# Row broadcasts by transpose, and a new order of the shift copy and weight splits around the residual steps

A Trainium2 kernel in raw Bass, reviewed for correctness before it was run.

## The reference

~~~python
import math
import jax, jax.numpy as jnp
from jax import lax
import numpy as np
D_MODEL = 1024
BATCH = 1
SEQ = 1024
DEPTH = 2
SSM_HEADS = 16
SSM_HEAD_DIM = 64
SSM_INNER = SSM_HEADS * SSM_HEAD_DIM
SSM_GROUPS = 2
SSM_STATE = 128
SSM_CONV = 5
SSM_CHUNK = 128
SSM_XBC = SSM_INNER + 2 * SSM_GROUPS * SSM_STATE
POOL_WIDTH = D_MODEL
POOL_WINDOWS = (2, 4, 8, 16)
POOL_GROUP = POOL_WIDTH // len(POOL_WINDOWS)
EVEN_IN = SSM_INNER + SSM_XBC + 2 * SSM_HEADS + POOL_WIDTH
EVEN_MIX = SSM_INNER + POOL_WIDTH
ATT_HEADS = 8
ATT_HEAD_DIM = 64
ATT_BLOCK = 128
REL_BUCKETS = 32
REL_MAX_DIST = 128
FF = 2816
FF_CONV = 3
EPS = 1e-6
N_EVEN = (DEPTH + 1) // 2
N_ODD = DEPTH // 2
kernel_name = 'hybrid_ssd_pool_diffattn_encoder'
def rmsnorm(x, g):
    xf = x.astype(jnp.float32)
    y = xf * lax.rsqrt(jnp.mean(xf * xf, axis=-1, keepdims=True) + EPS)
    return (y * g.astype(jnp.float32)).astype(x.dtype)
def dwconv(x, w, b):
    width = w.shape[0]
    y = lax.conv_general_dilated(
        x, w[:, None, :].astype(x.dtype), window_strides=(1,),
        padding=[(width // 2, width // 2)],
        dimension_numbers=('NWC', 'WIO', 'NWC'),
        feature_group_count=x.shape[-1])
    return y + b.astype(x.dtype)
def segsum_exp(a):
    cs = jnp.cumsum(a, axis=-1)
    diff = cs[..., :, None] - cs[..., None, :]
    t = a.shape[-1]
    mask = jnp.tril(jnp.ones((t, t), dtype=bool))
    return jnp.exp(jnp.where(mask, diff, -jnp.inf))
def ssd_scan(x, dt, A, Bm, Cm):
    b, l, h, p = x.shape
    g, n = Bm.shape[-2:]
    r = h // g
    L = SSM_CHUNK
    c = l // L
    xd = (x * dt[..., None]).reshape(b, c, L, g, r, p)
    Bc = Bm.reshape(b, c, L, g, n)
    Cc = Cm.reshape(b, c, L, g, n)
    a = (dt * A).reshape(b, c, L, g, r).transpose(0, 3, 4, 1, 2)
    a_cs = jnp.cumsum(a, axis=-1)
    Lmat = segsum_exp(a)
    y_diag = jnp.einsum('bclgn,bcsgn,bgrcls,bcsgrp->bclgrp', Cc, Bc, Lmat, xd)
    decay_states = jnp.exp(a_cs[..., -1:] - a_cs)
    states = jnp.einsum('bclgn,bgrcl,bclgrp->bcgrpn', Bc, decay_states, xd)
    states = jnp.concatenate([jnp.zeros_like(states[:, :1]), states], axis=1)
    decay_chunk = segsum_exp(jnp.pad(a_cs[..., -1], ((0, 0), (0, 0), (0, 0), (1, 0))))
    states = jnp.einsum('bgrzc,bcgrpn->bzgrpn', decay_chunk, states)[:, :-1]
    y_off = jnp.einsum('bclgn,bcgrpn,bgrcl->bclgrp', Cc, states, jnp.exp(a_cs))
    return (y_diag + y_off).reshape(b, l, h, p)
def multiscale_pool(u):
    bsz, s, _ = u.shape
    cs = jnp.pad(jnp.cumsum(u.astype(jnp.float32), axis=1), ((0, 0), (1, 0), (0, 0)))
    pos = jnp.arange(s)
    outs = []
    for gi, w in enumerate(POOL_WINDOWS):
        lo = jnp.clip(pos - w // 2, 0, s)
        hi = jnp.clip(pos - w // 2 + w, 0, s)
        seg = cs[:, :, gi * POOL_GROUP:(gi + 1) * POOL_GROUP]
        cnt = (hi - lo).astype(jnp.float32)
        outs.append((seg[:, hi] - seg[:, lo]) / cnt[None, :, None])
    mean = jnp.concatenate(outs, axis=-1)
    return (mean - u.astype(jnp.float32)).astype(u.dtype)
def even_mixer(h, w_in, conv_w, conv_b, dt_bias, a_log, d_skip, ssm_norm, pool_w, pool_scale, w_out):
    bsz, s, _ = h.shape
    proj = h @ w_in
    z, xbc, dt_raw, u = jnp.split(
        proj, [SSM_INNER, SSM_INNER + SSM_XBC, SSM_INNER + SSM_XBC + 2 * SSM_HEADS], axis=-1)
    xbc = jax.nn.silu(dwconv(xbc, conv_w, conv_b))
    xs, Bm, Cm = jnp.split(xbc, [SSM_INNER, SSM_INNER + SSM_GROUPS * SSM_STATE], axis=-1)
    xs = xs.astype(jnp.float32).reshape(bsz, s, SSM_HEADS, SSM_HEAD_DIM)
    Bm = Bm.astype(jnp.float32).reshape(bsz, s, SSM_GROUPS, SSM_STATE)
    Cm = Cm.astype(jnp.float32).reshape(bsz, s, SSM_GROUPS, SSM_STATE)
    dt = jax.nn.softplus(dt_raw.astype(jnp.float32) + dt_bias.astype(jnp.float32).reshape(-1))
    dt_f, dt_b = dt[..., :SSM_HEADS], dt[..., SSM_HEADS:]
    A = -jnp.exp(a_log.astype(jnp.float32))
    flip = lambda t: jnp.flip(t, axis=1)
    y_f = ssd_scan(xs, dt_f, A[0], Bm, Cm)
    y_b = flip(ssd_scan(flip(xs), flip(dt_b), A[1], flip(Bm), flip(Cm)))
    y = y_f + y_b + xs * d_skip.astype(jnp.float32)[:, None]
    y = y.reshape(bsz, s, SSM_INNER)
    y = rmsnorm(y * jax.nn.silu(z.astype(jnp.float32)), ssm_norm).astype(h.dtype)
    pg = multiscale_pool(u).reshape(bsz, s, len(POOL_WINDOWS), POOL_GROUP)
    yp = jnp.einsum('bsgc,gcd->bsgd', pg, pool_w).reshape(bsz, s, POOL_WIDTH) * pool_scale
    return jnp.concatenate([y, yp.astype(h.dtype)], axis=-1) @ w_out
def t5_bucket(rel):
    half = REL_BUCKETS // 2
    max_exact = half // 2
    ret = (rel > 0).astype(jnp.int32) * half
    n = jnp.abs(rel)
    nf = jnp.maximum(n, 1).astype(jnp.float32)
    large = max_exact + (jnp.log(nf / max_exact) / math.log(REL_MAX_DIST / max_exact)
                         * (half - max_exact)).astype(jnp.int32)
    large = jnp.minimum(large, half - 1)
    return ret + jnp.where(n < max_exact, n, large)
def odd_mixer(h, w_qkv, lam_q1, lam_k1, lam_q2, lam_k2, subln, w_o, rel_table, layer_idx):
    bsz, s, _ = h.shape
    H, dh = ATT_HEADS, ATT_HEAD_DIM
    q, k, v = jnp.split(h @ w_qkv, 3, axis=-1)
    q = q.reshape(bsz, s, H, 2, dh)
    k = k.reshape(bsz, s, H, 2, dh)
    v = v.reshape(bsz, s, H, 2 * dh)
    lam_init = 0.8 - 0.6 * math.exp(-0.3 * layer_idx)
    f32 = jnp.float32
    lam = (jnp.exp(jnp.sum(lam_q1.astype(f32) * lam_k1.astype(f32)))
           - jnp.exp(jnp.sum(lam_q2.astype(f32) * lam_k2.astype(f32))) + lam_init)
    nblk = s // ATT_BLOCK
    qb = jnp.moveaxis(q.reshape(bsz, nblk, ATT_BLOCK, H, 2, dh), 1, 0)
    kpos = jnp.arange(s)
    scale = dh ** -0.5
    def block(args):
        qi, i = args
        qpos = i * ATT_BLOCK + jnp.arange(ATT_BLOCK)
        bias = rel_table[t5_bucket(kpos[None, :] - qpos[:, None])]
        bias = bias.transpose(2, 0, 1).astype(f32)
        sc = jnp.einsum('bqhmd,bkhmd->bhmqk', qi, k).astype(f32) * scale + bias[None, :, None]
        p = jax.nn.softmax(sc, axis=-1)
        a = p[:, :, 0] - lam * p[:, :, 1]
        return jnp.einsum('bhqk,bkhe->bqhe', a.astype(v.dtype), v)
    o = lax.map(block, (qb, jnp.arange(nblk)))
    o = jnp.moveaxis(o, 0, 1).reshape(bsz, s, H, 2 * dh)
    o = rmsnorm(o, subln) * (1.0 - lam_init)
    return o.reshape(bsz, s, H * 2 * dh) @ w_o
def conv_glu(h, w_up, conv_w, conv_b, w_down):
    gate, val = jnp.split(h @ w_up, 2, axis=-1)
    gate = dwconv(gate, conv_w, conv_b)
    return (jax.nn.silu(gate) * val) @ w_down
def setup_inputs(seed: int = 0) -> dict:
    key = jax.random.key(seed)
    ks = iter(jax.random.split(key, 40))
    nrm = lambda shape, sc: jax.random.normal(next(ks), shape, jnp.float32) * sc
    D = D_MODEL
    x = nrm((BATCH, SEQ, D), 1.0)
    c = nrm((BATCH, D), 1.0)
    norm_g = 1.0 + nrm((DEPTH, 4, D), 0.05)
    w_ada = nrm((DEPTH, D, 6 * D), 0.5 * D ** -0.5)
    b_ada = nrm((DEPTH, 6 * D), 0.02)
    e_w_in = nrm((N_EVEN, D, EVEN_IN), D ** -0.5)
    e_conv_w = nrm((N_EVEN, SSM_CONV, SSM_XBC), SSM_CONV ** -0.5)
    e_conv_b = nrm((N_EVEN, SSM_XBC), 0.02)
    dt0 = jnp.exp(jax.random.uniform(next(ks), (N_EVEN, 2, SSM_HEADS), jnp.float32,
                                     math.log(1e-3), math.log(1e-1)))
    e_dt_bias = dt0 + jnp.log(-jnp.expm1(-dt0))
    e_a_log = jnp.log(jax.random.uniform(next(ks), (N_EVEN, 2, SSM_HEADS), jnp.float32, 1.0, 16.0))
    e_d_skip = 1.0 + nrm((N_EVEN, SSM_HEADS), 0.1)
    e_ssm_norm = 1.0 + nrm((N_EVEN, SSM_INNER), 0.05)
    e_pool_w = nrm((N_EVEN, len(POOL_WINDOWS), POOL_GROUP, POOL_GROUP), POOL_GROUP ** -0.5)
    e_pool_scale = 1.0 + nrm((N_EVEN, POOL_WIDTH), 0.1)
    e_w_out = nrm((N_EVEN, EVEN_MIX, D), EVEN_MIX ** -0.5)
    o_w_qkv = nrm((N_ODD, D, 3 * D), D ** -0.5)
    o_lam_q1 = nrm((N_ODD, ATT_HEAD_DIM), 0.1)
    o_lam_k1 = nrm((N_ODD, ATT_HEAD_DIM), 0.1)
    o_lam_q2 = nrm((N_ODD, ATT_HEAD_DIM), 0.1)
    o_lam_k2 = nrm((N_ODD, ATT_HEAD_DIM), 0.1)
    o_subln = 1.0 + nrm((N_ODD, 2 * ATT_HEAD_DIM), 0.05)
    o_w_o = nrm((N_ODD, D, D), D ** -0.5)
    rel_table = nrm((REL_BUCKETS, ATT_HEADS), 0.5)
    f_w_up = nrm((DEPTH, D, 2 * FF), D ** -0.5)
    f_conv_w = nrm((DEPTH, FF_CONV, FF), FF_CONV ** -0.5)
    f_conv_b = nrm((DEPTH, FF), 0.02)
    f_w_down = nrm((DEPTH, FF, D), FF ** -0.5)
    return {'x': x, 'c': c, 'norm_g': norm_g, 'w_ada': w_ada, 'b_ada': b_ada,
            'e_w_in': e_w_in, 'e_conv_w': e_conv_w, 'e_conv_b': e_conv_b,
            'e_dt_bias': e_dt_bias, 'e_a_log': e_a_log, 'e_d_skip': e_d_skip,
            'e_ssm_norm': e_ssm_norm, 'e_pool_w': e_pool_w, 'e_pool_scale': e_pool_scale,
            'e_w_out': e_w_out, 'o_w_qkv': o_w_qkv, 'o_lam_q1': o_lam_q1, 'o_lam_k1': o_lam_k1,
            'o_lam_q2': o_lam_q2, 'o_lam_k2': o_lam_k2, 'o_subln': o_subln, 'o_w_o': o_w_o,
            'rel_table': rel_table, 'f_w_up': f_w_up, 'f_conv_w': f_conv_w,
            'f_conv_b': f_conv_b, 'f_w_down': f_w_down}
def reference(x, c, norm_g, w_ada, b_ada, e_w_in, e_conv_w, e_conv_b, e_dt_bias, e_a_log,
              e_d_skip, e_ssm_norm, e_pool_w, e_pool_scale, e_w_out, o_w_qkv, o_lam_q1,
              o_lam_k1, o_lam_q2, o_lam_k2, o_subln, o_w_o, rel_table, f_w_up, f_conv_w,
              f_conv_b, f_w_down):
    cs = jax.nn.silu(c)
    for i in range(DEPTH):
        mod = (cs @ w_ada[i] + b_ada[i])[:, None, :]
        shift1, scale1, gate1, shift2, scale2, gate2 = jnp.split(mod, 6, axis=-1)
        hm = rmsnorm(x, norm_g[i, 0]) * (1.0 + scale1) + shift1
        if i % 2 == 0:
            e = i // 2
            out = even_mixer(hm, e_w_in[e], e_conv_w[e], e_conv_b[e], e_dt_bias[e], e_a_log[e],
                             e_d_skip[e], e_ssm_norm[e], e_pool_w[e], e_pool_scale[e], e_w_out[e])
        else:
            o = i // 2
            out = odd_mixer(hm, o_w_qkv[o], o_lam_q1[o], o_lam_k1[o], o_lam_q2[o], o_lam_k2[o],
                            o_subln[o], o_w_o[o], rel_table, i)
        x = x + gate1 * rmsnorm(out, norm_g[i, 1])
        hf = rmsnorm(x, norm_g[i, 2]) * (1.0 + scale2) + shift2
        x = x + gate2 * rmsnorm(conv_glu(hf, f_w_up[i], f_conv_w[i], f_conv_b[i], f_w_down[i]),
                                norm_g[i, 3])
    return x
_drawn_inputs = setup_inputs
def setup_inputs(seed=0):
    import zlib
    import numpy as np
    out = dict(_drawn_inputs(seed))
    spreads = {}
    factors = {'e_conv_b': 7.799,
     'e_d_skip': 6.274,
     'e_ssm_norm': 4.872,
     'o_lam_q2': 3.059,
     'o_subln': 3.936,
     'f_conv_b': 7.906}
    for name, (base, spread) in spreads.items():
        noise = np.random.default_rng([zlib.crc32(name.encode()), seed]).standard_normal(out[name].shape)
        drawn = base * np.exp(spread * noise) if base else spread * noise
        out[name] = __import__('jax').numpy.asarray(drawn.astype(out[name].dtype))
    for name, factor in factors.items():
        out[name] = (out[name] * factor).astype(out[name].dtype)
    return out
~~~

## The kernel before

This version passed the check below.

Parts that the change does not touch are left out, as marked.

~~~python
from contextlib import ExitStack
import numpy as np
import concourse.bass as bass
from concourse import mybir
P = 128
SEQ = 1024
D = 1024
KT = D // P
CH = SEQ // P
HALF = 512
SSM_HEADS, SSM_HEAD_DIM, SSM_GROUPS, SSM_STATE = 16, 64, 2, 128
HPG = SSM_HEADS // SSM_GROUPS
SSM_XBC = 1024 + 2 * SSM_GROUPS * SSM_STATE
POOL_WINDOWS = (2, 4, 8, 16)
ATT_HEADS, ATT_DH = 8, 64
FF = 2816
EPS = 1e-6
LAM_INIT = 0.8 - 0.6 * float(np.exp(-0.3))
MASKED = -float(2 ** 100)
STRIP = 2048 - P
F32 = mybir.dt.float32
F32R = mybir.dt.float32r
ALU = mybir.AluOpType
ACT = mybir.ActivationFunctionType
ds = bass.ds
P_BADA, P_C, P_SSMN, P_PSC, P_SUBLN = 0, 96, 104, 112, 120
P_NG, P_CW = 0, 64
P_FCW, P_FCB, P_CB = 0, 66, 110
U_DT, U_U, U_XS, U_Z = 0, 1, 9, 21
U_OUTB, U_OUTA = 29, 37
U_FFN0, U_ATT, U_WO, U_FFN1 = 45, 53, 77, 85
PAIR_LAG = 2
ADA_START, ADA_XS, ADA_Z, ADA_END = 8, 24, 34, 48
ADA_PE, ADA_DVE = (0, 1, 2, 4), (3, 5, 6, 7)
ADA_IN_XS = (1, 1, 1, 1, 1, 0, 1, 1, 1, 1, 1, 0)
def build(nc, io, out):
    ctx = ExitStack()
    with ctx:
        base = (nc.sbuf_base + 31) // 32 * 32
        KB = 1024
        def at(name, kb, shape, dt=F32):
            return nc.alloc_sbuf_tensor_at(name, shape, dt, offset=base + int(kb * KB))
        def sem(name):
            return ctx.enter_context(nc.semaphore(name))
        X = at("x_res", 0, [P, KT, SEQ])
# ... lines 46 to 51 left out
        AR = 120
# ... lines 53 to 55 left out
        O = at("mix_out", AR + 49, [P, KT, SEQ])
# ... lines 57 to 64 left out
        CPW = 1028
        cp = at("conv_in", AR + 64, [P, 2, CPW])
        ca = at("conv_acc", AR + 72.25, [P, 2, SEQ])
        UPW = 1040
# ... lines 69 to 75 left out
        MS = AR + 82
        ident = at("ident", MS, [P, P])
        ones = at("ones", MS + 0.5, [P, P])
        par = at("params", MS + 1, [P, 4, P])
# ... lines 80 to 82 left out
        std = at("std", MS + 3.6875, [P, 8])
        rs = at("rstd", MS + 3.75, [P, 8])
        eps = at("eps", MS + 3.8125, [P, 8])
        lamv = at("lam_v", MS + 3.875, [P, 8])
        ada_r = [at("ada_part0", AR + 80.25, [P, 256]), at("ada_part1", MS + 4.25, [P, 256])]
        nlam = at("neg_lam", MS + 3.9375, [P, 8])
        NR = ADA_END - ADA_START
        pick = at("pick_row", MS + 5.25, [P, 2 * NR - 1])
        SHIFTS = ((0, 3), (1, 0), (1, 3))
# ... lines 92 to 94 left out
        pG = ctx.enter_context(nc.psum_tensor("psum_gemm", [P, 2, 1024], F32))
        pM = ctx.enter_context(nc.psum_tensor("psum_misc", [P, 2, 1024], F32))
        def scratch(name, shape):
            return nc.dram_tensor(name, shape, F32, kind="Internal").ap()
# ... lines 99 to 108 left out
        X_OUT, X_BACK = 32, 48
# ... lines 110 to 128 left out
        s_resV = sem("residual_added")
        s_hf, s_pair, s_wf = sem("unnormed_done"), sem("first_pair_step"), sem("w_first_loaded")
        s_raw = sem("unnormed_copied")
        s_small = sem("dve_steps_done")
        AT_FIRST, AT_KQ = (15, 23), 19
# ... lines 134 to 149 left out
        def split_hi(act, u0, i=0):
# ... lines 151 to 154 left out
            act.activation(w_hi[:, s], w_raw[:, s], ACT.Copy).then_inc(s_hi, 1)
        def split_lo(dve, u0, i=0):
            s = u0 % 2
            dve.wait_ge(s_hi, u0 + 1 + 2 * i)
# ... lines 159 to 174 left out
        KIND = "xOOXOXOXO"
# ... lines 176 to 178 left out
        LO_POOL = 5
        def o_squares_act(act, e, ready):
            for k in range(KT):
                ready(k)
                if k >= 3:
                    act.wait_ge(s_addV, add_v[e] + k - 2)
                act.activation(sq[:, k % 2] if k else sq_sum[:], O[:, k], ACT.Square).then_inc(s_sq, 1)
        def o_square_dve(dve, e, k):
            dve.wait_ge(s_sq, KT * e + k + 1)
            if k >= 2:
                dve.wait_ge(s_addV, add_v[e] + k - 1)
            dve.tensor_tensor(sq_sum[:], sq_sum[:], sq[:, k % 2], ALU.add).then_inc(s_addV, 1)
        def x_squares_act(act, ready):
            for k in range(KT):
                ready(k)
                act.activation(O[:, k], X[:, k], ACT.Square).then_inc(s_sq, 1)
        def add_squares(eng, e, dst, src, added):
            eng.wait_ge(s_sq, KT * e + max(dst, src) + 1)
            eng.tensor_tensor(O[:, dst], O[:, dst], O[:, src], ALU.add).then_inc(added, 1)
        def sums_pe(pe, tile, first=True, last=True):
            for c in range(CH):
                mm = pe.matmul(pM[:, 1, c:c + 1], tile[:, c * P:(c + 1) * P], ones[:, 0:1],
                               start=(first and c == 0), stop=last, skip_group_check=True)
            if last:
                mm.then_inc(s_squ, 1)
        def rows_slot(e):
            return int(e in (1, 5))
        def rows_pe(pe, e):
            pe.wait_ge(s_rs, e + 1)
            for c in range(CH):
                last = pe.matmul(pM[:, rows_slot(e), c * P:(c + 1) * P], rs[:, c:c + 1].to_broadcast([P, P]), ident[:],
                                 start=True, stop=True)
            last.then_inc(s_R, 1)
        def std_act(act, e):
            act.wait_ge(s_squ, e + 1)
            act.activation(std[:, 0:8], pM[:, 1, 0:8], ACT.Sqrt, bias=eps[:, 0:1], scale=1.0 / D).then_inc(s_std, 1)
        def rstd_dve(dve, e):
            dve.wait_ge(s_std, e + 1)
            dve.reciprocal(rs[:, 0:8], std[:, 0:8]).then_inc(s_rs, 1)
        def scale_dve(dve, e, src, a):
            dve.wait_ge(s_R, e + 1)
            for k in range(KT):
                dve.scalar_tensor_tensor(O[:, k], src[:, k], a(k), pM[:, rows_slot(e)], ALU.mult, ALU.mult).then_inc(s_t1, 1)
                yield k
        def res_v(e, k):
            return KT * (e // 2 - 1) + k + 1
        def shift_pe(pe, e, u, x):
            s = (u + x) % 2
            pe.wait_ge(s_lo, u + x + 1)
            for w in (w_hi, w_lo):
                for k in range(KT):
                    mm = pe.matmul(pG[:, 0, 2 * x:2 * x + 2], w[:, s, k * P:(k + 1) * P],
                                   bhl[:, e // 2 - 1, k], start=(w is w_hi and k == 0), stop=(w is w_lo and k == KT - 1),
                                   skip_group_check=True)
            mm.then_inc(s_used, 1)
        def shift_act(act, u):
            act.wait_ge(s_used, u + 2)
            act.activation(cv[:].rearrange("p x b -> p (x b)"), pG[:, 0, 0:4], ACT.Copy)
        def shift_dve(dve, e):
            dve.wait_ge(s_hf, KT * (e // 2 - 1) + 1)
            dve.tensor_tensor(c_in[:], cv[:, :, 0], cv[:, :, 1], ALU.add).then_inc(s_small, 1)
        def unnormed_pe(pe, e, dst):
            n = e // 2 - 1
            pe.wait_ge(s_wf, 32 * (n + 1))
            def unit(k, x):
                for h in range(2):
                    c = slice(h * HALF, (h + 1) * HALF)
                    mm = pe.matmul(dst(x)[:, c], w_f[:, x, k * P:(k + 1) * P], Hf[:, k, c], start=(k == 0), stop=(k == KT - 1))
                if x == 1:
                    mm.then_inc(s_pair, 1)
            for k in range(KT):
                pe.wait_ge(s_hf, KT * n + k + 1)
                unit(k, 0)
                if k == KT - 1:
                    rows_pe(pe, e + 1)
                unit(k, 1)
                if k == KT - 2:
                    pe.wait_ge(s_addV, add_v[e + 2])
                    sums_pe(pe, O[:, 0])
        def load_first(sp, e, u, srcs):
            sp.wait_ge(s_used, u)
            if e == 2:
                sp.wait_ge(s_eva, 8)
            for x in range(2):
                sp.dma_start(w_f[:, x, :].rearrange("p (k c) -> p k c", k=KT), srcs[x]).then_inc(s_wf, 16)
        def keep_clock_pe(pe, e, n):
            o = (pM if e == 2 else pG)[:, 1, HALF:]
            for _ in range(n):
                pe.matmul(o, Hh[:, 0, 0:P], Hh[:, 0, 0:HALF], start=True, stop=True)
        def residual(who, eng, e, g, a=None, u=None):
            last = e == 8
            n = KT * (e // 2 - 1)
            if who == "pe":
                if e == 2:
                    eng.wait_ge(s_eva, 7)
                if not last:
                    shift_pe(eng, e, u, 0)
                keep_clock_pe(eng, e, 8)
                eng.wait_ge(s_addV, add_v[e + 1])
                sums_pe(eng, sq_sum)
                keep_clock_pe(eng, e, 3)
                rows_pe(eng, e)
                if not last:
                    keep_clock_pe(eng, e, 6)
                    shift_pe(eng, e, u, 1)
            elif who == "act":
                std_act(eng, e)
                if not last:
                    shift_act(eng, u)
                    for k in range(KT):
                        eng.wait_ge(s_resV, res_v(e, k))
                        eng.activation(Hf[:, k], X[:, k], ACT.Copy, scale=a(k)).then_inc(s_hf, 1)
                        eng.activation(O[:, k], X[:, k], ACT.Square).then_inc(s_sq, 1)
            elif who == "dve":
                rstd_dve(eng, e)
                for k in scale_dve(eng, e, O, g):
                    eng.wait_ge(s_t1, KT * e + k + 1)
                    eng.tensor_tensor(X[:, k], X[:, k], O[:, k], ALU.add).then_inc(s_resV, 1)
                if not last:
                    shift_dve(eng, e)
                    for k in range(1, KT):
                        if k > 1:
                            eng.wait_ge(s_addV, add_v[e + 1] + k - 1)
                        add_squares(eng, e + 1, 0, k, s_addV)
        def lo_pool(n):
            return LO_POOL if n < 1 else 0
        lo_base = [sum(KT - lo_pool(m) for m in range(n)) for n in range(6)]
        def norm(who, eng, e, src, a, b, between=None, after_first=None):
            between = between or (lambda eng: None)
            n = splits[e]
            np = lo_pool(n)
            def lo(k, done):
                eng.wait_ge(s_nh, KT * n + k + 1)
                if b and who == "pool":
                    eng.wait_ge(s_nt, k + 1)
                if b and who == "dve":
                    i = eng.scalar_tensor_tensor(Hl[:, k], O[:, k], b(k), Hh[:, k].bitcast(F32), ALU.add, ALU.subtract)
                else:
                    i = eng.tensor_tensor(Hl[:, k], O[:, k], Hh[:, k].bitcast(F32), ALU.subtract)
                i.then_inc(done, 1)
            if who == "pe":
# ... lines 320 to 437 left out
        def sp_program(sp):
# ... lines 439 to 470 left out
            sp.dma_start(pool_w[:], io["e_pool_w"][0].rearrange("g (k p) d -> p (g k) d", p=P)).then_inc(s_pconst, 16)
            sp.dma_start(edge[:], io["pool_edge"].rearrange("(o g) e -> o g e", o=1).to_broadcast([P, 4, 16])
                         ).then_inc(s_pconst, 16)
            load_unit(sp, 2, 0, unit_src(w_in, 0, 8, in_cols(2), P))
# ... lines 475 to 487 left out
        def stream_rest(sp):
# ... lines 489 to 492 left out
            pairs(U_OUTB + 2, 6, lambda j: unit_src(w_out, 8, 8, (j + 2) * P, P))
            pairs(U_OUTA, 8, lambda j: unit_src(w_out, 0, 8, j * P, P))
            ffn_stream(sp, 0, U_FFN0)
            wq = io["o_w_qkv"][0]
# ... lines 497 to 506 left out
            for j in range(8):
                if j == 4:
                    sp.wait_ge(s_xsp, X_BACK + 16)
                    sp.wait_ge(s_ol, 2 * KT)
                    sp.dma_start(X[:], x_dram.rearrange("k p s -> p k s")).then_inc(s_xsp, 16)
                load_unit(sp, U_WO + j, 0, unit_src(io["o_w_o"][0], 0, 8, j * P, P))
            ffn_stream(sp, 1, U_FFN1)
        def ffn_stream(sp, layer, u0):
            L = layer
# ... lines 516 to 597 left out
        def setup_pool(pool):
            pool.memset(ident[:], 0.0).then_inc(s_ident, 1)
            pool.memset(ones[:], 1.0).then_inc(s_ident, 1)
            pool.memset(eps[:], EPS).then_inc(s_ident, 1)
            pool.memset(pick[:], 0.0).then_inc(s_ident, 1)
            pool.wait_ge(s_ident, 4)
            pool.memset(pick[:, NR - 1:NR], 1.0).then_inc(s_ident, 1)
            pool.affine_select(out=ident[:], in_=ident[:], compare_op=ALU.not_equal, fill=1.0, base=0,
                               pattern=[[-1, P]], channel_multiplier=1).then_inc(s_ident, 1)
            pool.wait_ge(s_fc, 4)
            pool.dma_start(f_dram, frow[:]).then_inc(s_fs, 16)
            pool.wait_ge(s_small, 1)
        PR = (121, 124, 122, 66)
        def setup_pe(pe):
            pe.wait_ge(s_ident, 6)
            pe.wait_ge(s_par, 16 * 11)
            for t in range(4):
                last = pe.transpose(pM[:, 0, t * P:t * P + PR[t]], rows[0:PR[t], t, :], ident[0:PR[t], 0:PR[t]])
            last.then_inc(s_parT, 1)
            pe.wait_ge(s_lam, 1)
# ... lines 618 to 623 left out
            for j in range(KT):
# ... lines 625 to 630 left out
                for c in range(CH):
                    last = pe.transpose(pG[:, j % 2, c * P:(c + 1) * P], xin[:, c, j * P:(j + 1) * P], ident[:])
                last.then_inc(s_xT, 1)
            pe.wait_ge(s_cs, 1)
# ... lines 635 to 686 left out
        def first_mods_dve(dve):
            ada_dve(dve, ADA_DVE[1])
            ada_dve(dve, ADA_DVE[2])
            for u in range(2):
                split_lo(dve, u)
            ada_dve(dve, ADA_DVE[3])
            dve.wait_ge(s_red, ADA_START)
# ... lines 694 to 831 left out
        def inproj_dve(dve):
# ... lines 833 to 837 left out
            dve.wait_ge(s_init, 8)
            split_lo(dve, 2)
            dve.wait_ge(s_pconst, 32)
            e = 0
            adds = 0
            for j in range(8):
                u, s, g = U_U + j, j % 2, 3 - j // 2
                adds += g + 1
                w = (ta, tb)[g % 2]
                split_lo(dve, u + 2)
                for b in ada_of(u)[:1 if j >= 4 else 2]:
                    ada_dve(dve, b)
# ... lines 850 to 926 left out
        LOAD_A = 3
# ... lines 928 to 930 left out
        OUTA_LAG = 2
        s_oh, s_ol = sem("split_hi_done"), sem("split_lo_done")
        s_evb, s_accs = sem("outb_then_c11"), sem("acc_saved")
        def mods_pe(pe):
            pe.wait_ge(s_mods, 2)
            for m in range(2):
                mm = pe.transpose(pM[:, 1, m * NR:(m + 1) * NR], ada_r[1][0:NR, m * P:(m + 1) * P], ident[0:NR, 0:NR])
            mm.then_inc(s_red, 1)
        def mods_dve(dve):
# ... lines 940 to 959 left out
        BS = at("B_S", AR + 48, [P, CH, 256])
# ... lines 961 to 985 left out
        E_ = at("decays", 32, [P, 2, 2, SEQ])
        W_ = at("chunk_weights", 48, [P, 4, SEQ])
# ... lines 988 to 1011 left out
        NC_CONST = 14
        def z_tile(j):
            return cp[:, j % 2, 0:SEQ] if j < 4 else z_out[:, j % 2]
        def ssd_loads(pool):
            pool.wait_ge(s_silu, 12)
            pool.dma_start(dtT[:], dt_dram).then_inc(s_sdl, 16)
            pool.dma_start(dskip[:], io["e_d_skip"].to_broadcast([P, 16])).then_inc(s_sdl, 16)
            pool.dma_start(dtb[:], io["e_dt_bias"].rearrange("a b c -> a (b c)").to_broadcast([P, 32])).then_inc(s_sdl, 16)
            pool.dma_start(alog[:], io["e_a_log"].rearrange("a b c -> a (b c)").to_broadcast([P, 32])).then_inc(s_sdl, 16)
        def ssd_consts(pool):
            for x in range(2):
# ... lines 1023 to 1042 left out
            pool.tensor_copy(maskR[:], mask[:]).then_inc(s_sc, 1)
            pool.tensor_copy(identR[:], ident[:]).then_inc(s_sc, 1)
            pool.tensor_copy(selR[:], sel[:]).then_inc(s_sc, 1)
            assert n + 3 == NC_CONST
        def xs_turn(pe, c):
# ... lines 1048 to 1052 left out
            for j in range(KT):
                last = pe.transpose(pM[:, 0, j * P:(j + 1) * P], xbc[:, j, c * P:(c + 1) * P], ident[:])
            last.then_inc(s_xst[c % 2], 1)
        def dt_turn(pe):
            pe.wait_ge(s_sdl, 64)
            for c in range(CH):
                last = pe.transpose(pM[:, 1, c * 32:(c + 1) * 32], dtT[:, c * P:(c + 1) * P], ident[0:32, 0:32])
            last.then_inc(s_bt, 1)
        def cumsum_pe(pe):
# ... lines 1062 to 1068 left out
        def cs_rows_pe(pe):
            pe.wait_ge(s_csc, 3)
            for c in range(CH):
                last = pe.transpose(pM[0:32, 0, c * P:(c + 1) * P], csS[:, c], ident[:])
            last.then_inc(s_cs2, 1)
        def scores_pe(pe, g):
# ... lines 1075 to 1078 left out
        def b_turn(pe, h):
            pe.wait_ge(s_gm, h + 1)
            for c in range(4 * h, 4 * h + 4):
                for g in range(2):
                    o = (c % 4) * 256 + g * P
                    last = pe.transpose(pM[:, 1 - h, o:o + P], xbc[:, 8 + g, c * P:(c + 1) * P], ident[:])
            last.then_inc(s_bt, 1)
        def xs_copy(act, c):
# ... lines 1087 to 1104 left out
        def softplus_dve(dve, part):
# ... lines 1106 to 1111 left out
            if part == 0:
                dve.wait_ge(s_bt, 1)
                then(dve.tensor_tensor(v3, pM[:, 1, 0:256].rearrange("p (c h) -> p c h", c=CH),
                                       dtb[:].rearrange("p (o h) -> p o h", o=1).to_broadcast([P, CH, 32]), ALU.add))
                then(dve.scalar_tensor_tensor(ax, v, -1.0, v, ALU.mult, ALU.max))
                return
# ... lines 1118 to 1128 left out
            dve.wait_ge(s_spe, 2)
            na = alog[:].rearrange("p (o h) -> p o h", o=1).to_broadcast([P, CH, 32])
            then(dve.scalar_tensor_tensor(aS[:], dtS[:], -1.0, na, ALU.mult, ALU.mult))
            assert sp_n[0] == 17, sp_n
            dve.tensor_scalar(lnd[:], dtS[:], 1e-37, None, ALU.max).then_inc(s_lndt, 1)
        FWD, BWD = slice(0, 16), slice(16, 32)
# ... lines 1135 to 1158 left out
        def diag_pe(pe):
# ... lines 1160 to 1175 left out
            for h in range(SSM_HEADS):
                for d in range(2):
# ... lines 1178 to 1183 left out
                    for n in range(8 if h < 2 else 1):
                        pe.matmul(pG[:, d, n % 2 * HALF:(n % 2 + 1) * HALF], identR[:],
                                  maskR[:, d:d + 1].to_broadcast([P, 4, P]), start=True, stop=True)
                    if h == d == 0:
                        pe.wait_ge(s_T2l, 1)
                    for n in range(2):
                        pe.matmul(pG[:, d, n * HALF:(n + 1) * HALF], selR[:, hd:hd + 1].to_broadcast([64, P]),
                                  T2[:, n * HALF:(n + 1) * HALF], start=True, stop=False)
                    for n in range(2):
                        o = pG[:, d, n * HALF:(n + 1) * HALF]
                        last = pe.matmul(o, identR[:], maskR[:, d:d + 1].to_broadcast([P, 4, P]), start=False, stop=True)
                    last.then_inc(s_dif[d], 1)
                if h == 0:
# ... lines 1197 to 1254 left out
        def heads_of(t, c, d):
            return t[:, c, 16 * d:16 * d + 16].rearrange("p (h o) -> p h o", o=1).to_broadcast([P, 16, 64])
        def as_heads(ap):
            return ap.rearrange("p (h q) -> p h q", h=16)
# ... lines 1259 to 1344 left out
        def off_dve(dve):
# ... lines 1346 to 1348 left out
            for t in range(CH):
                for d in range(2):
# ... lines 1351 to 1354 left out
                    if d and t:
                        split_lo(dve, U_OUTB + t + 1)
                    if t >= 1:
                        dve.wait_ge(s_off[d], t)
# ... lines 1359 to 1369 left out
                    elif t == 0:
                        dve.wait_ge(s_Sp[d], 1)
                        dve.tensor_copy(st[:, d], pG[:, 0]).then_inc(s_st[d], 1)
            split_lo(dve, U_OUTB + CH + 1)
        acc_in = at("acc_in", AR, [P, KT, SEQ])
        row_f = at("row_factor", AR + 32, [P, SEQ])
# ... lines 1376 to 1379 left out
        def outa_pe(pe):
            def turn(j):
# ... lines 1382 to 1388 left out
                for c in range(CH):
                    last = pe.transpose(pM[:, j % 2, c * P:(c + 1) * P], yS[:, c, j * P:(j + 1) * P], ident[:])
                last.then_inc(s_yt, 1)
            def unit(j, ks):
                mm = gemm_tile(pe, U_OUTA + j, outa_ps(j), rh=Hh, rl=Hl, ks=ks)
                if ks[-1] == KT - 1:
                    mm.then_inc(s_used, 1)
            ready = normed(pe, 1)
            turn(0)
            turn(1)
            pe.wait_ge(s_lo, U_OUTA + 2)
            pe.wait_ge(s_evb, 8)
            for step in range(KT + OUTA_LAG):
# ... lines 1402 to 1408 left out
                if step == KT - 1:
                    pe.wait_ge(s_yz, KT)
                    pe.wait_ge(s_addV, add_v[2])
                    sums_pe(pe, sq_sum)
            pe.wait_ge(s_lo, U_OUTA + 3)
            unit(2, range(0, 3))
            rows_pe(pe, 1)
            unit(2, range(3, KT))
            for j in range(3, 8):
                pe.wait_ge(s_lo, U_OUTA + j + 1)
                pe.wait_ge(s_t1, KT + j - 2)
                unit(j, range(KT))
        def outa_act(act):
            act.wait_ge(s_used, U_OUTA)
            for k in range(KT):
                act.wait_ge(s_yz, k + 1)
                act.activation(Hh[:, k], O[:, k], ACT.Copy, scale=ssm_norm(k)).then_inc(s_nh, 1)
                act.activation(zT[:, k] if k else sq_sum[:], O[:, k], ACT.Square).then_inc(s_sq, 1)
            split_hi(act, U_OUTA + 2)
            std_act(act, 1)
            act.wait_ge(s_addV, add_v[2])
            act.dma_start(X[:], x_dram.rearrange("k p s -> p k s")).then_inc(s_xsp, 16)
            split_hi(act, U_OUTA + 3)
            act.wait_ge(s_R, 2)
            act.activation(row_f[:], pM[:, 1], ACT.Copy).then_inc(s_rowc, 1)
            def ready(j):
                act.wait_ge(s_used, U_OUTA + j + 1)
                if j >= 2:
                    split_hi(act, U_OUTA + j + 2)
                act.wait_ge(s_eva, j + 1)
            o_squares_act(act, 2, ready)
        def outa_dve(dve):
# ... lines 1441 to 1445 left out
                dve.wait_ge(s_yt, j + 1)
                dve.tensor_tensor(O[:, j], pM[:, j % 2], zT[:, j], ALU.mult).then_inc(s_yz, 1)
            def lo(k):
                dve.wait_ge(s_nh, KT + k + 1)
                dve.scalar_tensor_tensor(Hl[:, k], O[:, k], ssm_norm(k), Hh[:, k].bitcast(F32), ALU.mult, ALU.subtract
                                         ).then_inc(s_nlV, 1)
            def square(k):
                dve.wait_ge(s_sq, KT + k + 1)
                if k >= 2:
                    dve.wait_ge(s_addV, add_v[1] + k - 1)
                dve.tensor_tensor(sq_sum[:], sq_sum[:], zT[:, k], ALU.add).then_inc(s_addV, 1)
            gate(0)
            gate(1)
            for k in range(KT):
                lo(k)
                if k + 2 < KT:
                    gate(k + 2)
                if k:
                    square(k)
            split_lo(dve, U_OUTA + 2)
            rstd_dve(dve, 1)
            split_lo(dve, U_OUTA + 3)
            dve.wait_ge(s_rowc, 1)
            for j in range(8):
                dve.wait_ge(s_used, U_OUTA + j + 1)
                dve.tensor_tensor(O[:, j], outa_ps(j), row_f[:], ALU.mult).then_inc(s_t1, 1)
                dve.wait_ge(s_t1, KT + j + 1)
                if j in (0, LOAD_A):
                    dve.wait_ge(s_ypl[j > 0], 48)
                dve.tensor_tensor(O[:, j], O[:, j], acc_in[:, j], ALU.add).then_inc(s_eva, 1)
                if j >= 2:
                    split_lo(dve, U_OUTA + j + 2)
                if j:
                    o_square_dve(dve, 2, j)
        def outa_pool(pool):
            pool.wait_ge(s_yt, KT)
            load_tiles(pool, acc_in, acc_dram)
        STD = 4
        PAIRS = 22 - STD
        RING_UP = 7 * PAIRS
        PIECES = ([(x, q) for q in range(6) for x in (0, 1)] + [(u, q) for u in range(2, 8) for q in range(6)]
                  + [(x, q) for q in range(6) for x in (8, 9)] + [(u, q) for u in range(10, 15) for q in range(6)]
                  + [(15, q) for q in (4, 5, 0, 1, 2, 3)])
        RING = RING_UP + len(PIECES)
        def piece_k(q):
            return 2 if q == 5 else 4
        def unit_end(u):
            return RING_UP + max(m for m, piece in enumerate(PIECES) if piece[0] == u)
        def res_step(r):
            n, k = divmod(r, 22)
            return 168 + k // 4 if n else 121 + k // 2 + (k >= 20)
        def res_lo_done(L, r):
            return (s_rlV, s_rlP)[r % 2], 22 * L + r // 2 + 1
        gp = at("gate_in", AR + 32, [P, SEQ + 2])
        gp_b = at("gate_in_b", AR + 8, [P, SEQ + 2])
        gc = at("gate_act", AR + 36.25, [P, SEQ])
        v_raw = at("value_raw", AR + 40.5, [P, SEQ])
        val = at("value", AR + 28, [P, SEQ])
        raw_b = at("pair_raw", AR + 40.5, [P, 2, 1024])
        S12 = at("w_sums12", 108, [P, 2, HALF])
        S34 = at("w_sums34", 116, [P, 2, HALF])
        s1_t = at("p1_snap", 104, [P, HALF])
        u2_t = at("u2", 106, [P, HALF])
        u3_t = at("u3", 112, [P, HALF])
        Ah = at("ring_hi", AR, [P, 7, HALF], F32R)
        Al = at("ring_lo", AR + 14, [P, 7, HALF], F32R)
        T1h, T1l, T2h, T2l = (at(n, 8 * i, [P, 4, HALF], F32R) for i, n in enumerate(("t1_hi", "t1_lo", "t2_hi", "t2_lo")))
        OR = at("mix_out_r", AR + 49, [P, KT, SEQ], F32R)
        LO_, HI_ = slice(0, HALF), slice(HALF, SEQ)
# ... lines 1515 to 1531 left out
        START = {id(s): n for s, n in ((s_wh, 32), (s_wl, 16), (s_pp, 16), (s_cb, 16), (s_mul, 16), (s_th, 2), (s_rh, 4),
# ... lines 1533 to 1537 left out
        LAG = 2
# ... lines 1539 to 1593 left out
        BANKS = dict(a=pG[:, 0, 0:HALF], b=pG[:, 0, HALF:SEQ], c=pG[:, 1, 0:HALF], d=pG[:, 1, HALF:SEQ], e=pM[:, 0, 0:HALF])
        def down_bank(u):
            return (pM[:, 1, 0:HALF], pM[:, 1, HALF:SEQ], pM[:, 0, HALF:SEQ])[u % 3]
        def x_turn(pe, n):
# ... lines 1598 to 1603 left out
            for c in range(CH):
                last = pe.transpose(pG[:, n % 2, c * P:(c + 1) * P], X[:, n, c * P:(c + 1) * P], ident[:])
            last.then_inc(s_xT, 1)
        def x_copy(act, n):
            ge(act, s_xT, KT + n + 1)
            act.activation(x_t[:, n], pG[:, n % 2].rearrange("p (c q) -> p c q", c=CH), ACT.Copy).then_inc(s_xC, 1)
        def gate_row_pe(pe):
            ge(pe, s_xC, 2 * KT)
            for k in range(KT):
                last = pe.matmul(pG[:, 0, k * P:(k + 1) * P], coef[:, 7, k:k + 1].to_broadcast([P, P]), ident[:],
                                 start=True, stop=True)
            last.then_inc(s_R, 1)
# ... lines 1616 to 1700 left out
        def ffn_early_dve(dve, u0):
            for x in range(2):
                split_lo(dve, u0 + 2 + x)
        def ffn_first_act(act, L, u0):
            ge(act, s_init, 10 + 4 * L)
# ... lines 1706 to 1801 left out
        def ffn_dve(dve, L, u0):
# ... lines 1803 to 1857 left out
            first()
            split_lo(dve, u0 + 4)
            conv_rest(0)
            ffn_pads_b_dve(dve)
            split_lo(dve, u0 + 5)
            dve.tensor_tensor(dbias[:], mods[:, L * 48 + 28:L * 48 + 32], mods[:, L * 48 + 24:L * 48 + 28], ALU.subtract
                              ).then_inc(s_tr, 1)
# ... lines 1865 to 1870 left out
            t_sum(1, O[:, 4:8, HI_], O[:, 0:4, HI_])
            split_lo(dve, u0 + 6)
            gated(1)
            t_sum(2, O[:, 4:8, LO_], O[:, 4:8, HI_])
# ... lines 1875 to 1877 left out
            conv(2)
            split_lo(dve, u0 + 7)
            ge(dve, s_th, 10 * L + 1)
            dve.tensor_tensor(T1l[:], O[:, 0:4, HI_], T1h[:].bitcast(F32), ALU.subtract).then_inc(s_tlO, 1)
# ... lines 1882 to 1899 left out
            for x in range(RING):
# ... lines 1901 to 1923 left out
                if not L and x - RING_UP in (92, 94):
                    split_lo(dve, U_ATT + (x - RING_UP - 92) // 2)
                for u in range(16):
                    if unit_end(u) != x:
# ... lines 1928 to 1937 left out
        def finish(dve, c):
# ... lines 1939 to 1945 left out
            ge(dve, s_std, 8 + c + 1)
            dve.reciprocal(rs[:, c:c + 1], std[:, c:c + 1]).then_inc(s_rs, 1)
            ge(dve, s_t1, KT * 8 + c + 1)
            ge(dve, s_rs, 8 + c + 1)
            dve.scalar_tensor_tensor(O[:, c].rearrange("p (k q) -> p k q", k=KT), o_g[:].rearrange("p (k q) -> p k q", k=KT),
                                     rs[:, c:c + 1], x_t[:, :, c], ALU.mult, ALU.add).then_inc(s_fin, 1)
        def ffn_pool(pool, L):
            for p in range(PAIRS):
# ... lines 1954 to 2002 left out
        NB = ATT_HEADS * CH
        QM = 18
        O_STD, O_STEP = 2, 4
# ... lines 2006 to 2048 left out
        def att_early_dve(dve):
            split_lo(dve, U_ATT + 2)
            split_lo(dve, U_ATT + 3)
            dve.wait_ge(s_small, AT_KQ)
            dve.tensor_scalar(c_in[:, 1:2], c_in[:, 1:2], -ATT_DH ** -0.5, None, ALU.mult).then_inc(s_small, 1)
        def att_pe(pe):
# ... lines 2055 to 2089 left out
            def step(src, done, reader, value):
                if last_T[0]:
                    pe.wait_ge(*last_T[0])
                for c in range(CH):
                    mm = pe.transpose(pG[:, 1, c * P:(c + 1) * P], src(c), ident[:])
                mm.then_inc(done, 1)
                last_T[0] = (reader, value)
# ... lines 2097 to 2232 left out
        def att_dve(dve):
# ... lines 2234 to 2282 left out
            for j in range(2):
                dve.wait_ge(s_kqh, 2 * j + 2)
                i = (2, 0)[j]
                dve.scalar_tensor_tensor(qk[0][i + 1][:], t_kq[j][:], c_in[:, j:j + 1], qk[0][i][:].bitcast(F32), ALU.add,
                                         ALU.subtract).then_inc(s_kql, 2)
            split_lo(dve, U_ATT + 4)
            add_bias(0)
            v_lo(0)
            add_bias(1)
            combine(0)
            for g in range(-1, NB):
# ... lines 2294 to 2304 left out
                if e and e[2]:
                    split_lo(dve, U_ATT + 3 * e[0] + e[1] + 2)
                if g >= 0 and g % CH == CH - 1 and g + 1 < NB:
                    v_lo((g + 1) // CH)
# ... lines 2309 to 2317 left out
        def att_pool(pool):
# ... lines 2319 to 2326 left out
            for h in range(ATT_HEADS):
                pool.wait_ge(s_ors, h + 1)
                pool.tensor_tensor(o_t[:, h % 2], o_t[:, h % 2],
                                   o_rs[:, h % 2].rearrange("p (c o) -> p c o", o=1).to_broadcast([P, CH, P]), ALU.mult
                                   ).then_inc(s_of, 1)
                if h + 2 < ATT_HEADS:
# ... lines 2333 to 2337 left out
                if h == 5:
                    pool.wait_ge(s_used, U_WO)
                    pool.wait_ge(s_os, 96)
                    pool.dma_start(o_raw[:, 0:6], o_dram[0:6].rearrange("k p s -> p k s")).then_inc(s_ord[0], 16)
# ... lines 2342 to 2344 left out
        LAST = ATT_HEADS - 1
        def wo_pe(pe):
            pe.wait_ge(s_add, 2 * NB)
            def unit(j, ks):
                if ks[0] == 0:
                    pe.wait_ge(s_lo, U_WO + j + 1)
                    if j >= 2:
                        pe.wait_ge(s_eva, 8 + j - 1)
                return gemm_tile(pe, U_WO + j, pM[:, j % 2], rh=Hh, rl=Hl, ks=ks,
                                 k_wait=(lambda k: pe.wait_ge(s_ol, KT + k + 1)) if j == 0 else None)
            unit(0, range(0, LAST))
            pe.wait_ge(s_of, ATT_HEADS)
            pe.wait_ge(s_aTl, NB)
            for c in range(CH):
                mm = pe.transpose(pG[:, 1, c * P:(c + 1) * P], o_t[:, LAST % 2, c], ident[:])
            mm.then_inc(s_oT, 1)
            unit(0, range(LAST, KT)).then_inc(s_used, 1)
            for j in range(1, 8):
                unit(j, range(KT)).then_inc(s_used, 1)
        def wo_act(act):
            act.wait_ge(s_oT, ATT_HEADS)
            act.activation(Hh[:, LAST], pG[:, 1], ACT.Copy, scale=nlam[:, 4:5]).then_inc(s_oh, 1)
            def ready(j):
                act.wait_ge(s_used, U_WO + j + 1)
                split_hi(act, U_WO + j + 2)
                act.wait_ge(s_eva, 8 + j + 1)
            o_squares_act(act, 6, ready)
        def wo_dve(dve):
            dve.wait_ge(s_oh, 2 * KT)
            dve.scalar_tensor_tensor(Hl[:, LAST], pG[:, 1], nlam[:, 4:5], Hh[:, LAST].bitcast(F32), ALU.mult, ALU.subtract
                                     ).then_inc(s_ol, 1)
            for j in range(8):
                dve.wait_ge(s_used, U_WO + j + 1)
                dve.tensor_copy(O[:, j], pM[:, j % 2]).then_inc(s_eva, 1)
                split_lo(dve, U_WO + j + 2)
                if j:
                    o_square_dve(dve, 6, j)
        def out_sp(sp):
            y = out[0].rearrange("(c p) d -> p c d", p=P)
            for c in range(CH):
                sp.wait_ge(s_fin, c + 1)
                sp.dma_start(y[:, c], O[:, c]).then_inc(s_out, 16)
            sp.wait_ge(s_out, 16 * CH)
        def program(who, e):
            def do(fs):
                if fs.get(who):
                    fs[who](e)
            do(dict(pool=setup_pool, pe=setup_pe, act=setup_act, dve=setup_dve))
            norm(who, e, 0, X, a_of(0), mod_of(0, 0),
                 dict(pool=None, pe=ada_first_pe, act=first_split_act, dve=first_mods_dve)[who])
            do(dict(pool=inproj_pool, pe=inproj_pe, act=inproj_act, dve=inproj_dve))
            do(dict(pool=diag_pool, pe=diag_pe, act=diag_act, dve=diag_dve))
            do(dict(pool=off_pool, pe=off_pe, act=off_act, dve=off_dve))
            do(dict(pool=outa_pool, pe=outa_pe, act=outa_act, dve=outa_dve))
            if who == "dve":
                ffn_pads_dve(e, 0)
                e.wait_ge(s_xsp, X_BACK)
            residual(who, e, 2, lambda k: coef[:, 1, k:k + 1], a_of(2), U_FFN0)
            do(dict(pe=lambda e: ffn_first_pe(e, 0, U_FFN0)))
            do(dict(act=lambda e: ffn_early_act(e, U_FFN0), dve=lambda e: ffn_early_dve(e, U_FFN0)))
            norm(who, e, 3, X, a_of(2), mod_of(0, 3),
                 after_first=dict(act=lambda e: ffn_first_act(e, 0, U_FFN0)).get(who))
            do(dict(pe=lambda e: ffn_pe(e, 0, U_FFN0), act=lambda e: ffn_act(e, 0, U_FFN0),
                    dve=lambda e: ffn_dve(e, 0, U_FFN0)))
            if who == "pool":
                ffn_pool(e, 0)
            if who == "dve":
                e.wait_ge(s_xf, 32)
# ... lines 2413 to 2446 left out
_INS = ['x', 'c', 'norm_g', 'w_ada', 'b_ada', 'e_w_in', 'e_conv_w', 'e_conv_b', 'e_dt_bias', 'e_a_log', 'e_d_skip',
# ... lines 2448 to 2462 left out
def kernel(**inputs):
# ... lines 2464 to 2467 left out
    for name, a in [(n, inputs[n]) for n in _INS] + list(shape_tables().items()):
        a = np.ascontiguousarray(a)
        arrays[f"in_{name}"] = a
        io[name] = nc.dram_tensor(f"in_{name}", a.shape, mybir.dt.from_np(a.dtype), kind="ExternalInput").ap()
    out = nc.dram_tensor("out_0", (1, SEQ, D), F32, kind="ExternalOutput").ap()
# ... lines 2473 to 2476 left out
~~~

## The change

The change shortens the chain from the norm statistics to the first GEMM step after each residual. The reciprocal deviations are spread over the partitions with PE transposes instead of full fp32 matmuls. ACT produces the first scaled tile `Hf[:, 0]` before it copies the shift products out of PSUM, so that PE can start sooner. DVE adds the last square before it splits the last weight unit, which brings the sum of squares forward.

~~~diff
--- before.py
+++ after.py
@@ -205,10 +205,9 @@
             return int(e in (1, 5))
         def rows_pe(pe, e):
             pe.wait_ge(s_rs, e + 1)
             for c in range(CH):
-                last = pe.matmul(pM[:, rows_slot(e), c * P:(c + 1) * P], rs[:, c:c + 1].to_broadcast([P, P]), ident[:],
-                                 start=True, stop=True)
+                last = pe.transpose(pM[:, rows_slot(e), c * P:(c + 1) * P], rs[:, c:c + 1].to_broadcast([P, P]), ident[:])
             last.then_inc(s_R, 1)
         def std_act(act, e):
             act.wait_ge(s_squ, e + 1)
             act.activation(std[:, 0:8], pM[:, 1, 0:8], ACT.Sqrt, bias=eps[:, 0:1], scale=1.0 / D).then_inc(s_std, 1)
@@ -234,9 +233,9 @@
         def shift_act(act, u):
             act.wait_ge(s_used, u + 2)
             act.activation(cv[:].rearrange("p x b -> p (x b)"), pG[:, 0, 0:4], ACT.Copy)
         def shift_dve(dve, e):
-            dve.wait_ge(s_hf, KT * (e // 2 - 1) + 1)
+            dve.wait_ge(s_hf, KT * (e // 2 - 1) + 2)
             dve.tensor_tensor(c_in[:], cv[:, :, 0], cv[:, :, 1], ALU.add).then_inc(s_small, 1)
         def unnormed_pe(pe, e, dst):
             n = e // 2 - 1
             pe.wait_ge(s_wf, 32 * (n + 1))
@@ -283,10 +282,11 @@
                     shift_pe(eng, e, u, 1)
             elif who == "act":
                 std_act(eng, e)
                 if not last:
-                    shift_act(eng, u)
                     for k in range(KT):
+                        if k == 1:
+                            shift_act(eng, u)
                         eng.wait_ge(s_resV, res_v(e, k))
                         eng.activation(Hf[:, k], X[:, k], ACT.Copy, scale=a(k)).then_inc(s_hf, 1)
                         eng.activation(O[:, k], X[:, k], ACT.Square).then_inc(s_sq, 1)
             elif who == "dve":
@@ -1472,12 +1472,13 @@
                 dve.wait_ge(s_t1, KT + j + 1)
                 if j in (0, LOAD_A):
                     dve.wait_ge(s_ypl[j > 0], 48)
                 dve.tensor_tensor(O[:, j], O[:, j], acc_in[:, j], ALU.add).then_inc(s_eva, 1)
-                if j >= 2:
+                if 2 <= j < 7:
                     split_lo(dve, U_OUTA + j + 2)
                 if j:
                     o_square_dve(dve, 2, j)
+            split_lo(dve, U_OUTA + 9)
         def outa_pool(pool):
             pool.wait_ge(s_yt, KT)
             load_tiles(pool, acc_in, acc_dram)
         STD = 4
@@ -2375,11 +2376,13 @@
                                      ).then_inc(s_ol, 1)
             for j in range(8):
                 dve.wait_ge(s_used, U_WO + j + 1)
                 dve.tensor_copy(O[:, j], pM[:, j % 2]).then_inc(s_eva, 1)
-                split_lo(dve, U_WO + j + 2)
+                if j < 7:
+                    split_lo(dve, U_WO + j + 2)
                 if j:
                     o_square_dve(dve, 6, j)
+            split_lo(dve, U_WO + 9)
         def out_sp(sp):
             y = out[0].rearrange("(c p) d -> p c d", p=P)
             for c in range(CH):
                 sp.wait_ge(s_fin, c + 1)
~~~

## The check

The check is the build for the chip, then a run in the instruction-level simulator with its race detector on. The run must end, and the outputs must be finite and agree with the reference within bounds. The ways it can end:

A. it passes
B. a data race: two accesses to the same memory (SBUF, PSUM or DRAM) that nothing orders, a PSUM bank conflict among them
C. a semaphore race: a wait that different increments can meet, or an increment or clear that is not ordered with a wait and can change what the wait sees
D. deadlock or hang: instructions wait on each other for ever, whether the build finds the cycle, the simulator stops, or the run times out
E. NaN or inf turns up in an output or on the way
F. wrong values: finite, but they differ from the reference by more than the check allows
G. a read of memory that was never written or still holds another tile's data, or an access out of bounds
H. the build refuses the kernel: no space, an operand or instruction that the hardware rules do not allow, or a check of the builder such as low-precision accumulation
I. the chip stops the program with an error

## The review, before the run

**Shift copy against the first GEMM step (least trusted).** `shift_pe` writes `pG[:, 0, 2 * x:2 * x + 2]`, and `shift_act` reads `pG[:, 0, 0:4]` into `cv`. PE next writes in `unnormed_pe`, after `pe.wait_ge(s_hf, KT * n + k + 1)`.

Before the change, `shift_act` ran ahead of the whole `k` loop on ACT. The first `s_hf` increment therefore also said that the copy out of `pG[:, 0]` was finished. Now ACT issues `Hf[:, 0]` (s_hf = 8n+1), then the square of `X[:, 0]`, and only then `shift_act`. `shift_dve` was moved to `+ 2` to match. The wait in `unnormed_pe` was not, so k = 0 still needs only 8n+1.

Whether this matters depends on `dst(x)`, whose definition is not shown. For e = 2 it can be worked out:
- The two destinations are 1024 columns each, so they take four of the eight banks.
- `rows_pe(pe, 3)` has `rows_slot(3) = 0` and overwrites all of `pM[:, 0]` before `unit(7, 1)`.
- `sums_pe` starts a group in `pM[:, 1, 0:8]` between k = 6 and k = 7. That would clear and overwrite an open destination there.
- Only `pG[:, 0]` and `pG[:, 1]` remain. The same holds for e = 6, since `rows_slot(7) = 0`.

Whichever of the two is `dst(0)`, both units of k = 0 run behind the same wait. So `pG[:, 0, 0:512]` is written with `start=True` once s_hf reaches 8n+1.

Other possible orderings do not help in the code shown:
- `s_used` ≥ u+2 orders the shift matmuls before the copy. It does not order the copy before the next write.
- `s_wf` comes from a DMA that waits for `s_used` ≥ u, and at e = 2 for `s_eva`.
- `s_resV` and `s_R` precede `Hf[:, 0]`.

Only a wait in the unseen head of `ffn_first_pe` could close the gap, and the old order had no need of one.

The timing is bad as well. PE wakes at the end of `Hf[:, 0]`, while ACT still has a 1024-column square to run before the copy. PE would write the bank before or during ACT's read. The Trainium skill's PSUM page makes a TensorE write and a ScalarE read of one bank and quadrant at once a collision. Undetected, `c_in` would hold partial GEMM columns.

**`cv` to `c_in`.** `shift_act` precedes `Hf[:, 1]` on ACT, so DVE's wait for 8n+2 covers it as the old wait for 8n+1 did. DVE has issued all eight `s_resV` increments by then, so there is no cycle.

**`rows_pe`.** A matmul gives `rs.T @ ident`, and a transpose computes the same product. Shapes are [128,128] in and out, everything is F32, and the broadcast operand was already accepted as the stationary one. There are eight 128-column slices over two banks with no accumulation, and one `s_R` increment as before. For e = 1 and 5 it overwrites the sums in `pM[:, 1]`, but `s_rs` follows ACT's read through `s_std`. A builder rule against a step-0 transpose input is a small risk.

**`split_lo` in `outa_dve`.** j = 2..6 gives U_OUTA+4..U_OUTA+8, and the tail gives U_OUTA+9. The count and order are unchanged. PE's `shift_pe(…, 0)` needs s_lo ≥ 46, supplied at j = 6. `shift_pe(…, 1)` needs 47, supplied by the tail. The last `o_square_dve` waits for ACT's square, which needs `s_eva` 8 and `s_addV` counts already issued. No cycle.

**`split_lo` in `wo_dve`.** j = 0..6 gives U_WO+2..U_WO+8, and the tail gives U_WO+9. The two shift steps need s_lo ≥ 86 and 87. Safe for the same reason.

**Semaphore totals.** `s_hf`, `s_sq`, `s_lo`, `s_used` and `s_addV` keep their totals and increment order. No new uninitialised read appears.

Chances: A 13%, B 73%, C 2%, D 2%, E 1%, F 5%, G 1%, H 3%, I 0%.

Forecast: B.

## The result

The version failed with a data race.

~~~text
RaceCondition: Single-core race (core 0)
WRITE(h_unnormed_52) without proper synchronization with prior op READ(h_hi_50) which is PE instruction #3011, but this WRITE is only synchronized with PE instructions through #3005.
Prior Instruction I-4842 :  PE Matmult out=[dt.float32@psum_misc_set+1536:[[2048, 128], [1, 512]]] in=[dt.float32r@h_hi_50_set:[[8192, 128], [1, 512]], dt.float32r@h_hi_50_set:[[8192, 128], [1, 128]]] start_tensor_calc=True stop_tensor_calc=True tile_size=(128, 128) tile_position=(0, 0) 
Current Instruction I-16959 : ACT Activation wait:S[residual_added]>=1 out=[dt.float32@h_unnormed_52_set:[[8192, 128], [1, 1024]]] in=[dt.float32@x_res_49_set:[[8192, 128], [1, 1024]], 0, dt.float32@coef_81_set+16:[[64, 128], [1, 1]], 0] func=ActivationFunctionType.Copy  update:S[unnormed_done]++1
~~~

## The repair

A later version passed the same check. Against the failing version:

~~~diff
--- before.py
+++ after.py
@@ -228,19 +228,19 @@
                 for k in range(KT):
                     mm = pe.matmul(pG[:, 0, 2 * x:2 * x + 2], w[:, s, k * P:(k + 1) * P],
                                    bhl[:, e // 2 - 1, k], start=(w is w_hi and k == 0), stop=(w is w_lo and k == KT - 1),
                                    skip_group_check=True)
             mm.then_inc(s_used, 1)
         def shift_act(act, u):
             act.wait_ge(s_used, u + 2)
             act.activation(cv[:].rearrange("p x b -> p (x b)"), pG[:, 0, 0:4], ACT.Copy)
         def shift_dve(dve, e):
-            dve.wait_ge(s_hf, KT * (e // 2 - 1) + 2)
+            dve.wait_ge(s_hf, KT * (e // 2 - 1) + 1)
             dve.tensor_tensor(c_in[:], cv[:, :, 0], cv[:, :, 1], ALU.add).then_inc(s_small, 1)
         def unnormed_pe(pe, e, dst):
             n = e // 2 - 1
             pe.wait_ge(s_wf, 32 * (n + 1))
             def unit(k, x):
                 for h in range(2):
                     c = slice(h * HALF, (h + 1) * HALF)
                     mm = pe.matmul(dst(x)[:, c], w_f[:, x, k * P:(k + 1) * P], Hf[:, k, c], start=(k == 0), stop=(k == KT - 1))
                 if x == 1:
@@ -272,26 +272,27 @@
                     eng.wait_ge(s_eva, 7)
                 if not last:
                     shift_pe(eng, e, u, 0)
                 keep_clock_pe(eng, e, 8)
                 eng.wait_ge(s_addV, add_v[e + 1])
                 sums_pe(eng, sq_sum)
                 keep_clock_pe(eng, e, 3)
                 rows_pe(eng, e)
                 if not last:
-                    keep_clock_pe(eng, e, 6)
                     shift_pe(eng, e, u, 1)
+                    eng.wait_ge(s_wf, 32 * (e // 2))
+                    for _ in range(2):
+                        eng.matmul((pM if e == 2 else pG)[:, 1, HALF:], w_f[:, 0, 0:P], w_f[:, 0, 0:HALF], start=True, stop=True)
             elif who == "act":
                 std_act(eng, e)
                 if not last:
+                    shift_act(eng, u)
                     for k in range(KT):
-                        if k == 1:
-                            shift_act(eng, u)
                         eng.wait_ge(s_resV, res_v(e, k))
                         eng.activation(Hf[:, k], X[:, k], ACT.Copy, scale=a(k)).then_inc(s_hf, 1)
                         eng.activation(O[:, k], X[:, k], ACT.Square).then_inc(s_sq, 1)
             elif who == "dve":
                 rstd_dve(eng, e)
                 for k in scale_dve(eng, e, O, g):
                     eng.wait_ge(s_t1, KT * e + k + 1)
                     eng.tensor_tensor(X[:, k], X[:, k], O[:, k], ALU.add).then_inc(s_resV, 1)
                 if not last:
~~~

## Which parts matter

Each of these was run through the same check:

- only the part of the repair at lines 237 to 237 (from `dve.wait_ge(s_hf, KT * (e // 2 - 1) + 2)`) of the failing version: failed with a data race, as before
- only the part of the repair at lines 281 to 283 (from `keep_clock_pe(eng, e, 6)`) of the failing version: failed with a data race ("PsumBankConflict: PSUM bank conflict (core 0): PE WRITE(psum_gemm) and the earlier Activation READ(psum_gemm) both use PSUM bank 0, partitions 0-31, and nothing orders them: the earlier instruction is Activation instruction #460 and engine PE is only synchronized with Activation instructions through #458. Two engines may not access one 2048-byte PSUM bank within the same 32-partition quadrant at the same time, reads included and whether or not their bytes overlap (here partitions 0-127 on Activation and 0-127 on PE): the bank is one single-ported RAM per")
- only the part of the repair at lines 286 to 288 (from `for k in range(KT):`) of the failing version: passed the check

## Why

The fault is the new place of `shift_act(eng, u)` in the ACT branch of `residual`. It moved from in front of the `k` loop to `if k == 1:`, so ACT now issues `Hf[:, 0]` before it. In the old place the wait inside it, `act.wait_ge(s_used, u + 2)`, and the copy itself each protected something, and `Hf[:, 0]` now precedes both.

**The reported race.** The message says that a write to `h_unnormed` conflicts with a read of `h_hi`, so the two tensors share bytes. The writer is ACT's `Hf[:, k]` at e = 2, k = 0: its wait is `residual_added` ≥ 1, and `res_v(2, 0)` = 8·0 + 0 + 1 = 1. The reader is a `keep_clock_pe` matmul: it reads `Hh` for both operands and writes `psum_misc+1536`, which is `pM[:, 1, HALF:]`, the choice for e = 2.

On PE the order is `rows_pe(eng, e)`, then `keep_clock_pe(eng, e, 6)`, then `shift_pe(eng, e, u, 1)`. The chain that reaches ACT is the last transpose of `rows_pe` (`s_R`), DVE's scaling (`s_t1`), and DVE's residual add (`s_resV`). It covers PE only as far as the end of `rows_pe`. The numbers agree: synchronized through #3005, and the six clock matmuls are then #3006 to #3011, the one named.

Before the change, ACT first waited for `s_used` ≥ u + 2. The last matmul of `shift_pe(eng, e, u, 1)` raises it, and that matmul follows the six in PE's order. So those reads of `Hh` were finished before `Hf[:, 0]` was written.

**The second race.** Behind it lies a conflict on `pG[:, 0]`. `unnormed_pe` still starts k = 0 at `s_hf` ≥ 8n + 1, which no longer implies that `shift_act` has read the bank. The run with only lines 281 to 283 repaired removes the late `Hh` reads and meets exactly this: a PE write and an ACT read of `psum_gemm`, bank 0, with PE synchronized through ACT #458 and the read at #460. That fits `Hf[:, 0]` as #458, the square as #459 and the copy as #460.

**What repairs it.** Putting `shift_act(eng, u)` back in front of the loop (the part at 286 to 288) passes alone. It cures both races by a real order. The `s_used` wait again covers the six clock matmuls, and the copy again precedes the first `s_hf` increment on ACT.

The other two parts are not needed:
- `shift_dve` at `+ 1` alone leaves the failure as it was. With the old ACT order, `+ 1` is enough, and `+ 2` also passes.
- The clock matmuls that read `w_f` after `shift_pe` remove the first race only.

The transposes in `rows_pe` and the moved `split_lo` calls remain in the repaired version. They have nothing to do with the fault.

**Not settled.** The byte addresses of `Hf` and `Hh` are not printed. The full failing run names only e = 2; by the code every other e at which `last` is false has the same order, but no run names one. Keeping `Hf[:, 0]` first, with the clock matmuls changed and the k = 0 wait in `unnormed_pe` raised to 8n + 2, is not run.

## On a chip

The reported pair would probably leave the outputs alone, since the clock matmuls' product in `pM[:, 1, HALF:]` has no reader in the code printed. The second race would do harm if PE's write came before the copy, which would then read GEMM columns, or if the accesses overlapped: the Trainium skill's PSUM page says that a TensorE write and a ScalarE read in one bank and quadrant at once raise `PSUM_COLLISION`, end with status 1004 and mostly give the reader wrong data. No chip run is shown.

## The review in hindsight

The letter was right, and so was the line named as least trusted. The step that decided it was that `shift_dve` was moved to `+ 2` while "the wait in `unnormed_pe` was not, so k = 0 still needs only 8n+1". The run with only lines 281 to 283 repaired confirms that conflict in `psum_gemm` bank 0, with ACT counts #458 and #460.

The pair that the tool reported first was a different one, and the review does not mention it. At "`s_resV` and `s_R` precede `Hf[:, 0]`" it used these semaphores only to ask about the PSUM bank. It did not ask what else the `s_used` wait had held back from ACT's first write. The printed code shows `keep_clock_pe(eng, e, 6)` reading `Hh` after `rows_pe`, beyond the reach of `s_R`. That `Hf` overlaps `Hh` depends on declarations left out above, so the race itself could only be suspected.

The checks of `rows_pe`, both `split_lo` moves and the `cv` hand-over held: those lines pass in the repaired version, or in the partial repair that keeps `+ 2`.

## What to carry to other kernels

When an instruction is moved ahead of a wait, list everything that the wait ordered for the instructions that now precede it: the buffers they write as well as the bank that the waiting instruction reads. A semaphore covers the other engine at most up to the instruction that raises it, so look for helper work, such as clock-keeping matmuls, issued after that point. When a copy moves behind an increment, every waiter on that increment has to be checked again; here DVE's wait was raised and PE's was not. Removing the first race that is reported can uncover another with the same cause.
